# Double-buffering of the Winograd operand preparation, with its loads and sums re-timed across the last output-projection block and the first feed-forward pass

A Trainium2 kernel in Tile, reviewed for correctness before it was run.

## The reference

~~~python
import math
import jax, jax.numpy as jnp
from jax import lax
import numpy as np
D_MODEL = 1024
BATCH = 1
SEQ = 2048
DEPTH = 1
D_MIX = 2 * D_MODEL
HEAD_DIM = 64
A_WIDTH = D_MIX // 4
A_HEADS = A_WIDTH // HEAD_DIM
B_WIDTH = D_MIX // 4
B_HEADS = B_WIDTH // HEAD_DIM
C_WIDTH = D_MIX // 2
C_HEADS = C_WIDTH // HEAD_DIM
CONV_A_WIDTH = 31
GMLP_CHUNK = 128
SSM_STATE = 128
SSM_GROUPS = 2
SSM_CONV = 4
SSD_CHUNK = 128
D_CONV_C = C_WIDTH + 2 * SSM_GROUPS * SSM_STATE
D_IN_PROJ = 2 * A_WIDTH + 2 * B_WIDTH + C_WIDTH + D_CONV_C + C_HEADS
D_FF = 4 * D_MODEL
EPS = 1e-5
kernel_name = "hybrid_conv_gmlp_ssd_trunk"
def rmsnorm(x, g):
    xf = x.astype(jnp.float32)
    y = xf * lax.rsqrt(jnp.mean(xf * xf, axis=-1, keepdims=True) + EPS)
    return (y * g.astype(jnp.float32)).astype(x.dtype)
def head_layernorm(x, g, b, n_heads):
    lead = x.shape[:-1]
    xf = x.astype(jnp.float32).reshape(*lead, n_heads, -1)
    mu = jnp.mean(xf, axis=-1, keepdims=True)
    xc = xf - mu
    var = jnp.mean(xc * xc, axis=-1, keepdims=True)
    y = (xc * lax.rsqrt(var + EPS)).reshape(*lead, -1)
    return (y * g.astype(jnp.float32) + b.astype(jnp.float32)).astype(x.dtype)
def causal_dwconv(x, w, b):
    k, c = w.shape
    y = lax.conv_general_dilated(
        x, w[:, None, :].astype(x.dtype), window_strides=(1,), padding=[(k - 1, 0)],
        dimension_numbers=("NWC", "WIO", "NWC"), feature_group_count=c)
    return y + b.astype(x.dtype)
def conformer_mixer(a_val, a_gate, conv_w, conv_b, ln_g, ln_b):
    h = a_val * jax.nn.sigmoid(a_gate)
    h = causal_dwconv(h, conv_w, conv_b)
    h = head_layernorm(h, ln_g, ln_b, A_HEADS)
    return jax.nn.silu(h)
def gmlp_mixer(u, v, ln_g, ln_b, w_s, b_s):
    u = jax.nn.gelu(u, approximate=False)
    v = jax.nn.gelu(v, approximate=False)
    v = head_layernorm(v, ln_g, ln_b, B_HEADS)
    bsz, s, _ = v.shape
    nc = s // GMLP_CHUNK
    v = v.reshape(bsz, nc, GMLP_CHUNK, B_HEADS, HEAD_DIM)
    mask = jnp.tril(jnp.ones((GMLP_CHUNK, GMLP_CHUNK), dtype=bool))
    w = jnp.where(mask, w_s, jnp.zeros_like(w_s))
    mix = jnp.einsum("hts,bcshp->bcthp", w, v) + b_s.T[:, :, None]
    return (u.reshape(v.shape) * mix).reshape(bsz, s, B_WIDTH)
def ssd_chunked(x, dt, A, B, C):
    bsz, s, h, p = x.shape
    g, n = B.shape[2], B.shape[3]
    hg = h // g
    nc = s // SSD_CHUNK
    l = SSD_CHUNK
    xc = (x * dt[..., None]).reshape(bsz, nc, l, g, hg, p)
    a_cs = jnp.cumsum((dt * A).reshape(bsz, nc, l, g, hg), axis=2)
    Bc = B.reshape(bsz, nc, l, g, n)
    Cc = C.reshape(bsz, nc, l, g, n)
    a_t = jnp.moveaxis(a_cs, 2, -1)
    seg = a_t[..., :, None] - a_t[..., None, :]
    mask = jnp.tril(jnp.ones((l, l), dtype=bool))
    L = jnp.exp(jnp.where(mask, seg, -jnp.inf))
    CB = jnp.einsum("bclgn,bcsgn->bcgls", Cc, Bc)
    y_diag = jnp.einsum("bcghls,bcsghp->bclghp", CB[:, :, :, None] * L, xc)
    decay_states = jnp.exp(a_cs[:, :, -1:] - a_cs)
    states = jnp.einsum("bclgn,bclghp->bcghpn", Bc, xc * decay_states[..., None])
    chunk_decay = jnp.exp(a_cs[:, :, -1])
    def step(carry, inp):
        st, dec = inp
        return carry * dec[..., None, None] + st, carry
    init = jnp.zeros((bsz, g, hg, p, n), x.dtype)
    _, prev = lax.scan(step, init, (jnp.moveaxis(states, 1, 0), jnp.moveaxis(chunk_decay, 1, 0)))
    prev = jnp.moveaxis(prev, 0, 1)
    y_off = jnp.einsum("bclgn,bcghpn->bclghp", Cc, prev) * jnp.exp(a_cs)[..., None]
    return (y_diag + y_off).reshape(bsz, s, h, p)
def mamba2_mixer(z, xbc, dt_raw, conv_w, conv_b, dt_bias, a_log, d_skip, norm_g):
    xbc = jax.nn.silu(causal_dwconv(xbc, conv_w, conv_b))
    xs, Bm, Cm = jnp.split(xbc, [C_WIDTH, C_WIDTH + SSM_GROUPS * SSM_STATE], axis=-1)
    bsz, s, _ = xs.shape
    xs = xs.astype(jnp.float32).reshape(bsz, s, C_HEADS, HEAD_DIM)
    Bm = Bm.astype(jnp.float32).reshape(bsz, s, SSM_GROUPS, SSM_STATE)
    Cm = Cm.astype(jnp.float32).reshape(bsz, s, SSM_GROUPS, SSM_STATE)
    dt = jax.nn.softplus(dt_raw.astype(jnp.float32) + dt_bias.astype(jnp.float32))
    A = -jnp.exp(a_log.astype(jnp.float32))
    y = ssd_chunked(xs, dt, A, Bm, Cm) + d_skip.astype(jnp.float32)[:, None] * xs
    y = y.reshape(bsz, s, C_WIDTH) * jax.nn.silu(z.astype(jnp.float32))
    yg = y.reshape(bsz, s, SSM_GROUPS, -1)
    yg = yg * lax.rsqrt(jnp.mean(yg * yg, axis=-1, keepdims=True) + EPS)
    y = yg.reshape(bsz, s, C_WIDTH) * norm_g.astype(jnp.float32)
    return y.astype(z.dtype)
def setup_inputs(seed: int = 0) -> dict:
    key = jax.random.key(seed)
    ks = jax.random.split(key, 24)
    f32 = jnp.float32
    def nrm(k, shape, scale):
        return jax.random.normal(k, shape, f32) * scale
    dt0 = jnp.exp(jax.random.uniform(ks[13], (DEPTH, C_HEADS), f32) * (math.log(0.1) - math.log(0.001)) + math.log(0.001))
    return {
        "x": nrm(ks[0], (BATCH, SEQ, D_MODEL), 1.0),
        "norm1_g": 1.0 + nrm(ks[1], (DEPTH, D_MODEL), 0.02),
        "w_in": nrm(ks[2], (DEPTH, D_MODEL, D_IN_PROJ), D_MODEL ** -0.5),
        "conv_a_w": nrm(ks[3], (DEPTH, CONV_A_WIDTH, A_WIDTH), CONV_A_WIDTH ** -0.5),
        "conv_a_b": nrm(ks[4], (DEPTH, A_WIDTH), 0.02),
        "ln_a_g": 1.0 + nrm(ks[5], (DEPTH, A_WIDTH), 0.02),
        "ln_a_b": nrm(ks[6], (DEPTH, A_WIDTH), 0.02),
        "ln_b_g": 1.0 + nrm(ks[7], (DEPTH, B_WIDTH), 0.02),
        "ln_b_b": nrm(ks[8], (DEPTH, B_WIDTH), 0.02),
        "w_spatial": nrm(ks[9], (DEPTH, B_HEADS, GMLP_CHUNK, GMLP_CHUNK), GMLP_CHUNK ** -0.5),
        "b_spatial": 1.0 + nrm(ks[10], (DEPTH, B_HEADS, GMLP_CHUNK), 0.1),
        "conv_c_w": nrm(ks[11], (DEPTH, SSM_CONV, D_CONV_C), SSM_CONV ** -0.5),
        "conv_c_b": nrm(ks[12], (DEPTH, D_CONV_C), 0.02),
        "dt_bias": dt0 + jnp.log(-jnp.expm1(-dt0)),
        "a_log": jnp.log(jax.random.uniform(ks[14], (DEPTH, C_HEADS), f32, 1.0, 16.0)),
        "d_skip": 1.0 + nrm(ks[15], (DEPTH, C_HEADS), 0.1),
        "norm_c_g": 1.0 + nrm(ks[16], (DEPTH, C_WIDTH), 0.02),
        "w_out": nrm(ks[17], (DEPTH, D_MIX, D_MODEL), D_MIX ** -0.5),
        "norm2_g": 1.0 + nrm(ks[18], (DEPTH, D_MODEL), 0.02),
        "w_ff1": nrm(ks[19], (DEPTH, D_MODEL, D_FF), D_MODEL ** -0.5),
        "w_ff2": nrm(ks[20], (DEPTH, D_FF, D_MODEL), D_FF ** -0.5),
        "final_g": 1.0 + nrm(ks[21], (D_MODEL,), 0.02),
    }
def reference(x, norm1_g, w_in, conv_a_w, conv_a_b, ln_a_g, ln_a_b, ln_b_g, ln_b_b,
              w_spatial, b_spatial, conv_c_w, conv_c_b, dt_bias, a_log, d_skip, norm_c_g,
              w_out, norm2_g, w_ff1, w_ff2, final_g):
    split_idx = [A_WIDTH, 2 * A_WIDTH, 2 * A_WIDTH + B_WIDTH, 2 * A_WIDTH + 2 * B_WIDTH,
                 2 * A_WIDTH + 2 * B_WIDTH + C_WIDTH, 2 * A_WIDTH + 2 * B_WIDTH + C_WIDTH + D_CONV_C]
    for i in range(DEPTH):
        h = rmsnorm(x, norm1_g[i])
        proj = h @ w_in[i]
        a_val, a_gate, b_u, b_v, z, xbc, dt_raw = jnp.split(proj, split_idx, axis=-1)
        ya = conformer_mixer(a_val, a_gate, conv_a_w[i], conv_a_b[i], ln_a_g[i], ln_a_b[i])
        yb = gmlp_mixer(b_u, b_v, ln_b_g[i], ln_b_b[i], w_spatial[i], b_spatial[i])
        yc = mamba2_mixer(z, xbc, dt_raw, conv_c_w[i], conv_c_b[i], dt_bias[i], a_log[i],
                          d_skip[i], norm_c_g[i])
        x = x + jnp.concatenate([ya, yb, yc], axis=-1) @ w_out[i]
        h = rmsnorm(x, norm2_g[i])
        x = x + jnp.square(jax.nn.relu(h @ w_ff1[i])) @ w_ff2[i]
    return rmsnorm(x, final_g)
_first_inputs = setup_inputs
def setup_inputs(seed=0):
    import zlib
    import numpy as np
    out = dict(_first_inputs(seed))
    spreads = {}
    factors = {'conv_a_b': 6.085,
     'ln_a_g': 8.0,
     'ln_a_b': 8.0,
     'ln_b_g': 8.0,
     'ln_b_b': 8.0,
     'conv_c_b': 3.49,
     'd_skip': 2.77,
     'norm_c_g': 5.148,
     'norm2_g': 3.688,
     'final_g': 2.755}
    for name, (base, spread) in spreads.items():
        noise = np.random.default_rng([zlib.crc32(name.encode()), seed]).standard_normal(out[name].shape)
        drawn = base * np.exp(spread * noise) if base else spread * noise
        out[name] = __import__('jax').numpy.asarray(drawn.astype(out[name].dtype))
    for name, factor in factors.items():
        out[name] = (out[name] * factor).astype(out[name].dtype)
    return out
_narrow_inputs = setup_inputs
def setup_inputs(seed=0):
    out = dict(_narrow_inputs(seed))
    wider = {'ln_a_g': 4.78,
     'ln_a_b': 4.78,
     'ln_b_g': 7.91,
     'ln_b_b': 8.15,
     'b_spatial': 8.88,
     'norm_c_g': 4.0,
     'final_g': 3.12}
    for name, times in wider.items():
        mean = out[name].mean()
        out[name] = (mean + times * (out[name] - mean)).astype(out[name].dtype)
    return out
_drawn_inputs = setup_inputs
def setup_inputs(seed=0):
    import zlib
    import numpy as np
    out = dict(_drawn_inputs(seed))
    spreads = {}
    factors = {}
    for name, (base, spread) in spreads.items():
        noise = np.random.default_rng([zlib.crc32(name.encode()), seed]).standard_normal(out[name].shape)
        drawn = base * np.exp(spread * noise) if base else spread * noise
        out[name] = __import__('jax').numpy.asarray(drawn.astype(out[name].dtype))
    for name, factor in factors.items():
        out[name] = (out[name] * factor).astype(out[name].dtype)
    return out
~~~

## The kernel before

This version passed the check below.

Parts that the change does not touch are left out, as marked.

~~~python
import contextlib
from contextlib import ExitStack
import concourse.bass as bass
import concourse.tile as tile
from concourse import mybir
from concourse.masks import make_identity
from concourse._compat import with_exitstack
F32 = mybir.dt.float32
F32R = mybir.dt.float32r
AF = mybir.ActivationFunctionType
ALU = mybir.AluOpType
PSUM = bass.MemoryType.PSUM
DRAM = bass.MemoryType.DRAM
P = 128
S = 2048
D = 1024
T = 1024
NHALF = S // T
NB = T // 512
KT = D // P
NCH = T // P
EPS = 1e-5
A_OFF, U_OFF, V_OFF, Z_OFF, X_OFF, DT_OFF = 0, 1024, 1536, 2048, 3072, 4608
TAPS_A = 31
TAPS_C = 4
FB = 2
ORDER = ("a0 x8 x10 d0 x0 x1 a1 x2 x3 z0 z1 z2 z3 s0 a2 x9 x11 x4 x5 z4 a3 x6 x7 b0 b1 z5 b2 b3 z6 z7 s1",) * NHALF
RAWB = 4
EVAC, PRI_S, PRI_L, PRI_X = 600, 60, 150, 300
LAG_S, LAG_A1, LAG_A2, LAG_B1, LAG_B2, LAG_N, LAG_DT, LAG_H = 3000, 12000, 5000, 1000, 5000, 5000, 20000, 4000
LAG_I, LAG_E, LAG_X = 16000, 6000, -6000
# ... lines 32 to 38 left out
):
# ... lines 40 to 43 left out
    def pool(stack, name, bufs=1, **kw):
        return stack.enter_context(tc.tile_pool(name=name, bufs=bufs, **kw))
    dram = pool(ctx, "dram", space=DRAM)
    y_d = [dram.tile([2 * D, T], F32, name=f"y_d{h}") for h in range(NHALF)]
    xbc_d = [dram.tile([1536, T], F32, name=f"xbc_d{h}") for h in range(NHALF)]
    zs_d = [dram.tile([D, T], F32, name=f"zs_d{h}") for h in range(NHALF)]
    acs_d = [dram.tile([P, P], F32, name=f"acs_d{h}") for h in range(NHALF)]
    x1_d = [dram.tile([T, D], F32, name=f"x1_d{h}") for h in range(NHALF)]
    h2_d = [dram.tile([D, T], F32, name=f"h2_d{h}") for h in range(NHALF)]
# ... lines 53 to 66 left out
    def hi_lo(name):
        return (opnd.tile([P, 512], F32R, tag="hi", name=f"hi_{name}"),
                opnd.tile([P, 512], F32R, tag="lo", name=f"lo_{name}"))
    ident = const.tile([P, P], F32, name="ident")
    make_identity(nc, ident)
    mhalf = const.tile([P, 16], F32, name="mhalf")
    nc.vector.memset(mhalf, -0.5)
    vecs = const.tile([P, 56], F32, name="vecs")
    N1, N2, NG, CAB, LAG, LAB, LBG, LBB, CCB = 0, 8, 16, 24, 28, 32, 36, 40, 44
    tri = constm.tile([P, P], F32, name="tri")
# ... lines 77 to 79 left out
    ones = constm.tile([P, P], F32, name="ones")
    nc.vector.memset(ones, 1.0)
    cen = constm.tile([P, P], F32, name="cen")
# ... lines 83 to 86 left out
    avg512 = constm.tile([P, 2], F32, name="avg512")
    nc.vector.memset(avg512, 1.0 / 512)
    caw = constm.tile([P, TAPS_A * 4], F32, name="caw")
    ccw = constm.tile([P, TAPS_C * 12], F32, name="ccw")
    dsk = constm.tile([P, 8], F32, name="dsk")
    dtb = constm.tile([P, 16], F32, name="dtb")
    sel = constm.tile([P, 16], F32, name="sel")
# ... lines 94 to 96 left out
    negA = constm.tile([P, 16], F32, name="negA")
    bsp = constm.tile([P, 4, P], F32, name="bsp")
    wsT = constm.tile([P, 8, P], F32, name="wsT")
    def setup_load(rows):
        st = cv.tile([P, P], F32, tag="sm", name="st", bufs=3)
# ... lines 102 to 104 left out
    def setup_tr(st, n, dst):
        tp = psb.tile([P, 512], F32, tag="tr", name="tp")
# ... lines 107 to 110 left out
    def setup_rest():
# ... lines 112 to 120 left out
        dbc = cv.tile([P, 16], F32, tag="v8", name="dbc")
# ... lines 122 to 128 left out
        wsp = cv.tile([P, 8, P], F32, tag="aa", name="wsp", bufs=1)
# ... lines 130 to 138 left out
    def setup_spatial(wsp):
        yield clk.pe + 1500
        for q in range(2):
            tp = psb.tile([P, 512], F32, tag="tr", name="tpw")
# ... lines 143 to 146 left out
        for q in range(2):
            tp = psb.tile([P, 512], F32, tag="tr", name="tpr")
# ... lines 149 to 158 left out
    gens = []
    def V(n, after=0.0):
        clk.dve = max(clk.dve, clk.pe, after) + n / 0.96 + 70
        return clk.dve
    def A(n, after=0.0):
        clk.act = max(clk.act, clk.pe, after) + n / 1.2 + 150
        return clk.act
    def G(n, after=0.0):
        clk.pool = max(clk.pool, clk.pe, after) + n * 2.4 + 200
        return clk.pool
# ... lines 169 to 180 left out
    def finish(keys):
        while any(g[2] in keys for g in gens):
            clk.pe = max(clk.pe, min(g[0] for g in gens if g[2] in keys))
            pump()
    def spawn(gen, key):
        gens.append([clk.pe, gen, key])
    def evac():
        return tc.high_priority(offset=EVAC)
    def split_w(pl, src, nk, ncol, tag, name, rk, bufs=2, rbufs=2, rpl=None):
        hi = pl.tile([P, nk, ncol], F32R, tag=tag + "hi", name=f"whi_{name}", bufs=bufs)
        lo = pl.tile([P, nk, ncol], F32R, tag=tag + "lo", name=f"wlo_{name}", bufs=bufs)
        sv = src.rearrange("(k p) c -> p k c", p=P)
        with evac():
            for k0 in range(0, nk, rk):
                raw = (rpl or pl).tile([P, rk, ncol], F32, tag=tag + "raw", name=f"wraw_{name}_{k0}", bufs=rbufs)
# ... lines 196 to 210 left out
    def load_split(src, name, g=None):
        hi, lo = hi_lo(name)
        raw = const.tile([P, 512], F32, tag="raw", name=f"raw_{name}", bufs=RAWB)
# ... lines 214 to 223 left out
        return hi, lo
    def rstd_of(ss, n, scale, eps_first=True):
        nc.gpsimd.tensor_scalar(ss, ss, scale, EPS, op0=ALU.mult, op1=ALU.add)
        nc.gpsimd.tensor_tensor(ss, ss, mhalf[:, 0:n], op=ALU.pow)
# ... lines 228 to 231 left out
    ystat = constm.tile([P, NHALF * NCH * 2], F32, name="ystat")
    def ssd_load(h, c, g):
# ... lines 234 to 236 left out
        xch = ssd.tile([P, 6, P], F32, tag="xch", name=f"xch_{u}")
# ... lines 238 to 240 left out
        zs = ssd.tile([P, 4, P], F32, tag="zs", name=f"zs_{u}")
        nc.sync.dma_start(zs, zs_d[h].rearrange("(j p) t -> p j t", p=P)[:, 4 * g:4 * g + 4, tok])
        abc = ssd.tile([P, 8, P], F32, tag="abc", name=f"abc_{u}")
# ... lines 244 to 246 left out
    def ssd_s1(w, old):
# ... lines 248 to 251 left out
        tr = psb.tile([P, 512], F32, tag="tr", name=f"tr_{u}")
        nc.tensor.matmul(tr[:, 0:P], bT, cT, start=True, stop=True)
        nc.tensor.transpose(out=tr[:, P:2 * P], in_=bT, identity=ident)
        tx = psb.tile([P, 512], F32, tag="tr", name=f"tx_{u}")
# ... lines 256 to 260 left out
        cbm = ssd.tile([P, P], F32, tag="cbm", name=f"cbm_{u}")
        nc.vector.tensor_mul(cbm, tr[:, 0:P], tri)
        V(P)
        btok = ssd.tile([P, P], F32, tag="btok", name=f"btok_{u}")
        nc.scalar.copy(btok, tr[:, P:2 * P])
        A(P)
        xdt = ssd.tile([P, 512], F32, tag="xdt", name=f"xdt_{u}")
# ... lines 268 to 271 left out
        dec = ssd.tile([P, 16], F32, tag="dec", name=f"dec_{u}")
# ... lines 273 to 277 left out
        xdec = ssd.tile([P, 512], F32, tag="xdec", name=f"xdec_{u}", bufs=1)
# ... lines 279 to 281 left out
        e_t = ssd.tile([P, 8, P], F32, tag="e", name=f"e_{u}")
# ... lines 283 to 290 left out
        if not w["first"]:
            cx = ssd.tile([P, 4, P], F32, tag="cx", name=f"cx_{u}")
# ... lines 293 to 299 left out
    def ssd_s2(w):
        u, g, first, xdt, e_t, cx, xch = w["u"], w["g"], w["first"], w["xdt"], w["e"], w["cx"], w["xch"]
        if not first:
            op = psb.tile([P, 512], F32, tag="st", name=f"op_{u}", bufs=1)
# ... lines 304 to 310 left out
        yp = psb.tile([P, 512], F32, tag="y", name=f"yp_{u}", bufs=1)
# ... lines 312 to 317 left out
        y2 = ssd.tile([P, 4, P], F32, tag="y2", name=f"y2_{u}")
# ... lines 319 to 329 left out
        sq = ssd.tile([P, 4, P], F32, tag="sq", name=f"sq_{u}", bufs=1)
# ... lines 331 to 336 left out
    def ssd_state(w):
        u, g, first = w["u"], w["g"], w["first"]
        if not w["last"]:
            sp = psb.tile([P, 512], F32, tag="st", name=f"sp_{u}", bufs=1)
            nc.tensor.matmul(sp, w["btok"], w["xdec"], start=True, stop=True)
            clk.pe += 858
            if first:
                prev[g] = ssd.tile([P, 512], F32, tag=f"prev{g}", name=f"prev{g}", bufs=1)
# ... lines 345 to 352 left out
    def ssd_s3(w, tr):
        vp = tr[:, 2 * P:2 * P + 2]
        nc.tensor.matmul(vp, w["sq"][:, 0, :], avg512, start=True, stop=True)
        clk.pe += 212
        col = (w["h"] * 2 + w["g"]) * NCH + w["c"]
        nc.scalar.copy(ystat[:, col:col + 1], vp[:, 0:1])
        A(1)
    def ssd_half(h, g):
# ... lines 361 to 364 left out
        for i in range(n + 2):
# ... lines 366 to 372 left out
            with tc.high_priority(offset=PRI_S):
                if i < n:
                    ssd_s1(ws[i], old)
                elif old is not None:
                    ssd_s3(old, psb.tile([P, 512], F32, tag="tr", name=f"vp_{old['u']}"))
# ... lines 378 to 380 left out
    halo_a = constm.tile([P, 4, TAPS_A - 1], F32, name="halo_a")
    halo_c = constm.tile([P, 12, TAPS_C - 1], F32, name="halo_c")
    nc.vector.memset(halo_a, 0.0)
    nc.vector.memset(halo_c, 0.0)
    def norm1_load(h, nb, where):
        xs = []
        ss = constm.tile([P, 4], F32, tag="ss", name=f"ss_{h}_{nb}", bufs=2)
        for i, (pl, tag, n, bufs) in enumerate(where):
            r0 = h * T + nb * 512 + i * P
            parts = []
            junk = cv.tile([P, D], mybir.dt.bfloat16, tag="junk", name=f"junk_{h}_{nb}_{i}", bufs=1)
            for c0 in range(0, D, n):
                xt = pl.tile([P, n], F32, tag=tag, name=f"xt_{h}_{nb}_{i}_{c0}", bufs=bufs)
                nc.sync.dma_start(xt, x2[r0:r0 + P, c0:c0 + n])
                if c0 == 0:
                    nc.scalar.activation(junk[:, 0:n], xt, AF.Square, accum_out=ss[:, i:i + 1])
                else:
                    s2 = constm.tile([P, 1], F32, tag="ssb", name=f"ssb_{h}_{nb}_{i}")
                    nc.scalar.activation(junk[:, c0:c0 + n], xt, AF.Square, accum_out=s2)
                    nc.gpsimd.tensor_add(ss[:, i:i + 1], ss[:, i:i + 1], s2)
                A(n)
# ... lines 402 to 406 left out
            xs.append([parts[k * P // n][:, k * P % n:k * P % n + P] for k in range(KT)])
        return xs
    def norm1_tr(hT, xs, nb):
        hT[nb] = []
        for k in range(KT):
# ... lines 412 to 414 left out
            tp = pl.tile([P, 512], F32, tag=tag, name="tpx")
# ... lines 416 to 425 left out
    def proj(hT, w, n):
# ... lines 427 to 429 left out
        ps = psa.tile([P, 512], F32, tag="mm", name="mm")
# ... lines 431 to 435 left out
        mm3(pairs(), KT)
        return ps
    def centred(src, name):
        with tc.high_priority(offset=PRI_L):
            return centred_(src, name)
    def centred_(src, name):
        pc = psa.tile([P, 512], F32, tag="ln", name=f"pc_{name}")
        for i in range(4):
            nc.tensor.matmul(pc[:, i * P:(i + 1) * P], src[:, i * P:(i + 1) * P], cen, start=True, stop=True)
        clk.pe += 850
        sq = cv.tile([P, 512], F32, tag="sq", name=f"sq_{name}")
        nc.scalar.activation(sq, pc, AF.Square)
        t = A(512)
        v8 = cv.tile([P, 8], F32, tag="v8", name=f"v8_{name}")
        nc.vector.reduce_sum(v8, sq.rearrange("p (q e) -> p q e", e=64), axis=mybir.AxisListType.X)
        V(512, t)
        t = rstd_of(v8, 8, 1.0 / 64)
        nc.vector.tensor_mul(sq.rearrange("p (q e) -> p q e", e=64), pc.rearrange("p (q e) -> p q e", e=64),
                             v8.unsqueeze(2).to_broadcast([P, 8, 64]))
        V(512, t)
        return sq
    a_done = [0]
    def gen_a(h, t, ht):
        while a_done[0] < 4 * h + t:
            yield clk.pe + 1000
        acc = cv.tile([P, T], F32, tag="aa", name=f"ca_{h}_{t}", bufs=1)
# ... lines 462 to 471 left out
        for n in range(NB):
# ... lines 473 to 476 left out
            tp = psa.tile([P, 512], F32, tag="ln", name=f"ta_{h}_{t}_{n}")
# ... lines 478 to 480 left out
            yt = cv.tile([P, 512], F32, tag="yt", name=f"ya_{h}_{t}_{n}")
# ... lines 482 to 485 left out
    def seg_a(h, hT, t):
# ... lines 487 to 489 left out
        ht = cv.tile([P, TAPS_A - 1 + T], F32, tag="ha", name=f"ht_{h}_{t}", bufs=2)
# ... lines 491 to 493 left out
        def gate(n):
            pg = proj(hT, wg, n)
            sgs[n] = cv.tile([P, 512], F32, tag="ev", name=f"sg_{h}_{t}_{n}", bufs=3)
# ... lines 497 to 521 left out
    def gen_b(h, t, n, gv, ug):
# ... lines 523 to 525 left out
        pm = psa.tile([P, 512], F32, tag="ln", name="pm")
        for i in range(4):
            for j in range(2):
                nc.tensor.matmul(pm[64 * j:64 * j + 64, i * P:(i + 1) * P],
                                 vn[:, i * P + 64 * j:i * P + 64 * j + 64], wsT[:, 2 * t + j, :],
                                 start=True, stop=True)
        clk.pe += 8 * 142
        yt = cv.tile([P, 512], F32, tag="yt", name=f"yb_{h}_{t}_{n}")
# ... lines 534 to 540 left out
    def seg_b(h, hT, t):
# ... lines 542 to 544 left out
        for n in range(NB):
            pv = proj(hT, w, n)
            gv = cv.tile([P, 512], F32, tag="gv", name=f"gv_{h}_{t}_{n}", bufs=2)
# ... lines 548 to 552 left out
        for n in range(NB):
            pu = proj(hT, w, n)
            ug = cv.tile([P, 512], F32, tag="ev", name=f"ug_{h}_{t}_{n}", bufs=3)
# ... lines 556 to 569 left out
    def seg_x(h, hT, j):
        w = getw()
        for n in range(NB):
            ps = proj(hT, w, n)
            if n == 0:
                cin = cv.tile([P, TAPS_C - 1 + T], F32, tag="big", name=f"cin_{h}_{j}", bufs=4)
                acc = cv.tile([P, T], F32, tag="big", name=f"cc_{h}_{j}", bufs=4)
# ... lines 577 to 587 left out
    def gen_dt(h, drs):
        yield clk.act + 1500
        td = psa.tile([P, 512], F32, tag="ln", name="td")
        for n in range(NB):
            for i in range(4):
                c = n * 4 + i
                nc.tensor.matmul(td[:, c * 16:c * 16 + 16], drs[n][:, i * P:(i + 1) * P], sel, start=True, stop=True)
        sp = constm.tile([P, P], F32, tag="sp", name=f"sp{h}", bufs=2)
        nc.vector.tensor_add(sp.rearrange("p (c h) -> p c h", h=16), td[:, 0:P].rearrange("p (c h) -> p c h", h=16),
                             dtb.unsqueeze(1).to_broadcast([P, 8, 16]))
        e = cv.tile([P, P], F32, tag="sm", name="e", bufs=3)
        nc.scalar.activation(e, sp, AF.Abs)
        nc.scalar.activation(e, e, AF.Exp, scale=-1.0)
        l = cv.tile([P, P], F32, tag="sm", name="l", bufs=3)
        q = cv.tile([P, P], F32, tag="sm", name="q", bufs=3)
# ... lines 603 to 605 left out
        dz = cv.tile([P, P], F32, tag="sm2", name="dz", bufs=1)
# ... lines 607 to 613 left out
        da = cv.tile([P, P], F32, tag="sm", name="da", bufs=3)
# ... lines 615 to 618 left out
        pa = psa.tile([P, 512], F32, tag="ln", name="pa")
        nc.tensor.matmul(pa[:, 0:P], tri, da, start=True, stop=True)
        acs = constm.tile([P, P], F32, tag="acs", name=f"acs{h}", bufs=2)
        nc.vector.tensor_copy(acs, pa[:, 0:P])
        V(P)
        yield clk.dve + 1500
        pt = psa.tile([P, 512], F32, tag="ln", name="pt")
        nc.tensor.transpose(out=pt[:, 0:P], in_=acs, identity=ident)
        aT = cv.tile([P, P], F32, tag="sm", name="aT", bufs=3)
# ... lines 628 to 630 left out
    def seg_dt(h, hT):
        w = getw()
        drs = []
        for n in range(NB):
            if n == 1:
                finish([("h", 1)])
            ps = psa.tile([P, 512], F32, tag="mm", name="mm")
# ... lines 638 to 644 left out
            dr = cv.tile([P, 512], F32, tag="ev", name=f"dr_{h}_{n}", bufs=3)
# ... lines 646 to 650 left out
    def seg_z(h, hT, j):
        w = getw()
        for n in range(NB):
            ps = proj(hT, w, n)
            if (h, j) == (NHALF - 1, 7):
                zt = ssd.tile([P, 512], F32, tag="e", name=f"zt_{h}_{j}_{n}")
            else:
                zt = cv.tile([P, 512], F32, tag="ev", name=f"zt_{h}_{j}_{n}", bufs=3)
# ... lines 659 to 661 left out
            nc.gpsimd.dma_start(zs_d[h][j * P:(j + 1) * P, n * 512:n * 512 + 512], zt)
    ctx.enter_context(tc.manual_schedule(engines={mybir.EngineType.PE}))
    def wtile(h, off, t, nm):
        return split_w(wp, win[:, off + t * P:off + (t + 1) * P], KT, P, "w", f"{nm}{h}{t}", 4, 2, 3)
    steps = []
    wq = []
# ... lines 668 to 676 left out
    def prefetch():
        if wq:
            h, off, t, nm = wq.pop(0)
            if nm == "d":
                wd = wp.tile([P, KT, 32], F32, tag="whi", name=f"wdt{h}", bufs=2)
# ... lines 682 to 684 left out
            else:
                wpre.append(wtile(h, off, t, nm))
    def getw():
        prefetch()
        return wpre.pop(0)
    mids = []
    def mid():
# ... lines 692 to 694 left out
    BIG = [(cv, "big", D, 4)] * 4
# ... lines 696 to 707 left out
    def load_y(h, kb, n):
        return [load_split(y_d[h][(kb * 8 + k) * P:(kb * 8 + k + 1) * P, n * 512:n * 512 + 512],
                           f"y{h}{kb}{k}{n}", None if kb == 0 else vecs[:, NG + k:NG + k + 1]) for k in range(8)]
    first = [lambda: norm1_load(0, 1, [(ssd, "abc", D, 2)] * 2 + [(ssd, "e", D, 2)] * 2)]
    mids.append(lambda: spawn(setup_rest(), ("u", 0)))
    for i, (h, kind, t) in enumerate(steps):
        hT = hTs[h]
        if kind == "z" and t == 6 and h + 1 < NHALF:
            xs1 = norm1_load(h + 1, 0, BIG)
        if kind == "z" and t == 7:
            if h + 1 < NHALF:
                xs2 = norm1_load(h + 1, 1, [(cv, "ha", D, 2)] * 2 + [(cv, "aa", D, 1), (cv, "gv", 512, 2)])
            mids.append((lambda h=h: next_half(h + 1)) if h + 1 < NHALF else first_y)
        if kind == "a":
            seg_a(h, hT, t)
        elif kind == "b":
            seg_b(h, hT, t)
        elif kind == "d":
            seg_dt(h, hT)
        elif kind == "x":
            seg_x(h, hT, t)
        elif kind == "z":
            seg_z(h, hT, t)
        else:
            finish([("x", h), ("s", h if t else h - 1)])
            spawn(ssd_half(h, t), ("s", h))
            if t == 1 and h + 1 < NHALF:
                finish([("h", 0)])
                spawn(norm1_tr(hTs[h + 1], xs2, 1), ("h", 1))
    finish([("a", 1), ("b", 1), ("x", 1)])
    ph1.close()
    wo = pool(ph2, "wo", bufs=2, side="right", reuse_waits="tile")
    ac = pool(ph2, "ac", bufs=2 * NCH, side="right", reuse_waits="tile")
    r2 = const.tile([P, NHALF * NCH], F32, name="r2")
    ssp = const.tile([P, NHALF * NCH, 4], F32, name="ssp")
    def gen_n2(h, c0, nq, acc):
        last["x1"] = nc.sync.dma_start(
            x1_d[h][c0 * P:(c0 + 2) * P, nq * NQ:(nq + 1) * NQ].rearrange("(c p) d -> p c d", p=P), acc)
        yield clk.dve + LAG_N
        tp = psa.tile([P, 512], F32, tag="ln", name="tn2")
# ... lines 748 to 752 left out
        hs = wo.tile([P, 2, 2 * P], F32, tag="hs", name="hs", bufs=2)
        for kk in range(2):
            nc.scalar.activation(hs[:, kk, :], tp[:, kk * 2 * P:(kk + 1) * 2 * P], AF.Copy,
                                 scale=vecs[:, N2 + 2 * nq + kk:N2 + 2 * nq + kk + 1])
        A(512)
        last["hs"] = nc.gpsimd.dma_start(
            h2_d[h].rearrange("(k p) t -> p k t", p=P)[:, 2 * nq:2 * nq + 2, c0 * P:(c0 + 2) * P], hs)
        col = h * NCH + c0
        for j in range(2):
            junk = wo.tile([P, NQ], mybir.dt.bfloat16, tag="junk", name="junk2", bufs=2)
            nc.scalar.activation(junk, acc[:, j, :], AF.Square, accum_out=ssp[:, col + j, nq:nq + 1])
            A(NQ)
        if nq == 3:
            rr = r2[:, col:col + 2]
            nc.vector.reduce_sum(rr, ssp[:, col:col + 2, :], axis=mybir.AxisListType.X)
            nc.vector.tensor_scalar(rr, rr, 1.0 / D, EPS, op0=ALU.mult, op1=ALU.add)
            nc.vector.reciprocal(rr, rr)
    NQ = 256
    last = {}
    NF = 4 * D // P
    NP = 7
    PREP = [(0, k, c) for k in range(4) for c in (0, 256)] + [("w", k, c) for k in range(5) for c in (0, 256)]
    PREP += [(1, k, c) for k in range(4) for c in (0, 256)] + [("w", k, c) for k in range(5, 16) for c in (0, 256)]
    prepq = [0, 0]
    def prep(load=None, sums=None, after=None):
        n, m = prepq
        if sums and n > m:
            prep_sum(PREP[m], after)
            prepq[1] += 1
        if load and n < len(PREP):
            prep_load(PREP[n], after)
            prepq[0] += 1
    NPAIR = NF // 2
    t_d = [dram.tile([4, D // 2, 512], F32, name=f"t_d{h}") for h in range(NHALF)]
    f_d = [dram.tile([NP, 2 * D, 512], F32, name=f"f_d{h}") for h in range(NHALF)]
    w2t_d = dram.tile([4, 2 * D, D // 2], F32, name="w2t_d")
    TI = {3: 0, 4: 1, 6: 2, 1: 3}
    prp, prt = [], {}
    def behind(ins, other):
        if other is not None:
            tc.add_manual_dep(ins.ins, other.ins.name, mybir.DependencyInfo(
                mybir.DependencyClass.NoSync, mybir.DependencyReason.DATA), reason="order")
    def prep_load(key, after):
        x, k, c = key
        t = prt[key] = prp[0].tile([P, 4, 256], F32, tag="pr", name=f"pr_{x}_{k}{c}", bufs=1)
        for j in range(2):
            src = (wff2[(2 * k + j) * P:(2 * k + j + 1) * P, :] if x == "w" else
                   h2_d[x][(4 * j + k) * P:(4 * j + k + 1) * P, :])
            behind(nc.sync.dma_start(t[:, 2 * j:2 * j + 2, :],
                                     src.rearrange("p (i n) -> p i n", n=512)[:, :, c:c + 256]), after)
    def prep_sum(key, after):
        x, k, c = key
        t = prt.pop(key)
        b11, b12, b21, b22 = (t[:, i, :] for i in range(4))
        behind(nc.gpsimd.tensor_sub(b11, b12, b11), after)
        nc.gpsimd.tensor_sub(b12, b22, b12)
        nc.gpsimd.tensor_sub(b22, b22, b11)
# ... lines 810 to 814 left out
    XS = {}
    def load_xi(h, q):
        pl, bufs = (opnd, KT * NB) if q < 4 else (xb[0], 12)
        out_ = []
        for k in range(4):
            hi = pl.tile([P, 512], F32R, tag="hi", name=f"xhi_{h}_{q}_{k}", bufs=bufs)
            lo = pl.tile([P, 512], F32R, tag="lo", name=f"xlo_{h}_{q}_{k}", bufs=bufs)
            raw = const.tile([P, 512], F32, tag="raw", name=f"xr_{h}_{q}_{k}", bufs=RAWB)
# ... lines 823 to 832 left out
    WR, WS = {}, {}
    def load_w1(h, j):
        blk = {}
        for c in range(2):
            for kh in range(2):
                r = ffa.tile([P, 4, P], F32, tag="raw", name=f"w1_{h}_{j}_{c}{kh}", bufs=8)
                last["w1"] = nc.sync.dma_start(r, wff1[kh * 512:kh * 512 + 512, (2 * j + c) * P:(2 * j + c + 1) * P].rearrange(
                    "(k p) c -> p k c", p=P))
                blk[c, kh] = r
        WR[h, j] = [blk[0, 0], None, blk[0, 1], None, blk[1, 0], None, blk[1, 1]]
    def sum_w1(h, j, q):
        w = WR[h, j]
        a11, a12, a21, a22 = w[0], w[2], w[4], w[6]
        if q == 1:
            w[3], w[1] = [ffa.tile([P, 4, P], F32, tag="s", name=f"ws{i}_{h}_{j}", bufs=4) for i in range(2)]
            nc.gpsimd.tensor_add(w[3], a21, a22)
            nc.gpsimd.tensor_sub(w[1], w[3], a11)
        elif q == 4:
            nc.gpsimd.tensor_sub(a21, a11, a21)
        elif q == 5:
            nc.gpsimd.tensor_sub(w[1], a12, w[1])
            w[5] = w[1]
    def split_w1(h, j, q):
        hi = ffa.tile([P, 4, P], F32R, tag="hi", name=f"w1hi_{h}_{j}_{q}", bufs=5)
        lo = ffa.tile([P, 4, P], F32R, tag="lo", name=f"w1lo_{h}_{j}_{q}", bufs=5)
        split_to(WR[h, j][q], hi, lo)
        WS[h, j, q] = (hi, lo)
    def mm3c(ps, pairs, start, stop=True):
        for i, ((lh, ll), (rh, rl)) in enumerate(pairs):
            last = stop and i == len(pairs) - 1
            nc.tensor.matmul(ps, lh, rh, start=start and i == 0, stop=False, skip_group_check=True)
            nc.tensor.matmul(ps, lh, rl, start=False, stop=False, skip_group_check=True)
            nc.tensor.matmul(ps, ll, rh, start=False, stop=last, skip_group_check=True)
            clk.pe += 3 * 227.0
    def load_wo(h, kb, nq):
        return [split_w((wp, wo)[q], wout[kb * D + q * 512:kb * D + (q + 1) * 512, nq * NQ:(nq + 1) * NQ], 4, NQ, "w",
                        f"o{h}{kb}{nq}{q}", 2, 2, 3, wp) for q in range(2)]
    ys = ynext[0]
# ... lines 871 to 875 left out
    def load_x(h, nq):
        for c in range(0, NCH, 2):
            a = ac.tile([P, 2, NQ], F32, tag="acc", name=f"x1_{h}_{c}_{nq}")
            nc.sync.dma_start(a, x2[h * T + c * P:h * T + (c + 2) * P, nq * NQ:(nq + 1) * NQ].rearrange(
                "(c p) d -> p c d", p=P))
            accs[h, c, nq] = a
    load_x(0, 0)
    for bi, (h, kb) in enumerate(blocks):
        if kb == 1:
            yr = const.tile([P, 2 * NCH], F32, tag="yr", name=f"yr{h}", bufs=2)
            nc.vector.tensor_copy(yr, ystat[:, h * 2 * NCH:(h + 1) * 2 * NCH])
            rstd_of(yr, 2 * NCH, 1.0)
        if bi == len(blocks) - 1:
# ... lines 889 to 891 left out
            ffa = pool(ffst, "ffa", bufs=2, reuse_waits="tile")
            prp.append(pool(ffst, "prp", reuse_waits="tile"))
            ps3 = pool(ctx, "ps3", bufs=4, space=PSUM, reuse_waits="tile")
            finish([("n", 0)])
# ... lines 896 to 905 left out
        for nq in range(4):
            w = wn
            if wq2:
                wn = load_wo(*wq2.pop(0))
            if kb == 0 and nq < 3:
                load_x(h, nq + 1)
            elif kb == 1 and nq == 2 and h + 1 < NHALF:
                load_x(h + 1, 0)
            def operands(k, c):
                y = ys[c // 4][k]
                ts = slice(c % 4 * P, c % 4 * P + P)
                return (y[0][:, ts], y[1][:, ts]), (w[k // 4][0][:, k % 4, :], w[k // 4][1][:, k % 4, :])
            for c0 in range(0, NCH, 2):
                if nq == 3 and c0 == 4:
                    preload(0)
                if bi == len(blocks) - 1:
                    prep(sums=True, after=last.get("hs"))
                    prep(load=True, after=last.get("x1"))
                acc = accs[h, c0, nq]
                ps = psa.tile([P, 512], F32, tag="mm", name="mmo")
                if kb == 0:
                    mm3([[(ps[:, j * NQ:(j + 1) * NQ],) + operands(k, c0 + j) for j in range(2)]
                         for k in range(8)], 8)
                    with evac():
                        nc.vector.tensor_add(acc, acc, ps.rearrange("p (j n) -> p j n", n=NQ))
                    V(512)
                else:
                    ps1 = psa.tile([P, 512], F32, tag="mm", name="mmo1")
                    for g, pg in enumerate((ps, ps1)):
                        mm3([[(pg[:, j * NQ:(j + 1) * NQ],) + operands(4 * g + k, c0 + j) for j in range(2)]
                             for k in range(4)], 4)
                        for j in range(2):
                            c = c0 + j
                            with evac():
                                nc.vector.scalar_tensor_tensor(
                                    acc[:, j, :], pg[:, j * NQ:(j + 1) * NQ],
                                    yr[:, g * NCH + c:g * NCH + c + 1], acc[:, j, :],
                                    op0=ALU.mult, op1=ALU.add)
                            V(NQ)
                    spawn(gen_n2(h, c0, nq, acc), ("n", h))
        preload(1)
        ys = ynew
    prep(sums=True)
    GRP = 2
    LEADW, LEADS, LEAD1, LEADX, LEAD2, LEADB = 7, 5, 3, 9, 3, 16
# ... lines 951 to 953 left out
    PG = (8, 10, 11, 13)
    xb, fwp, ps4 = [], [], []
    def ahead1(n):
        for lead, f in ((LEADW, load_w1), (LEADS, sum_w1), (LEAD1, split_w1)):
            if 0 <= n + lead < len(seq1):
                h, j, q = seq1[n + lead]
                if f is not load_w1:
                    f(h, j, q)
                elif q == 0:
                    f(h, j)
        if 0 <= n + LEADX < len(seq1):
            h, j, q = seq1[n + LEADX]
            if h > 0 and j == 0:
                load_xi(h, q)
    def relu2(src, nm):
        f = fwp[0].tile([P, 512], F32, tag="ft", name=f"f_{nm}", bufs=7)
        nc.scalar.activation(f, src, AF.Relu)
        nc.scalar.activation(f, f, AF.Square)
        return f
    def ff1(n):
        h, j, q = seq1[n]
        nm = f"{h}_{j}"
        if q in (0, 1, 4):
            pp, tag = (ps4[0], "mm2") if q == 4 else (ps3, "mm")
            bank[j, "ababcbc"[q]] = pp.tile([P, 512], F32, tag=tag, name=f"f1{q}_{nm}")
# ... lines 979 to 981 left out
        def acc(tag):
            st[j, tag] = (fwp[0] if tag == "v" else ffa).tile([P, 512], F32, tag=tag, name=f"{tag}_{nm}", bufs=2)
            return st[j, tag]
        def store(i, t, eng):
            eng.dma_start(f_d[h][i, j * P:(j + 1) * P, :], t)
        def fsum(i):
            return fwp[0].tile([P, 512], F32, tag="fs", name=f"fs{i}_{nm}", bufs=6)
        with evac():
            if q == 0:
                nc.scalar.copy(acc("p1"), ps)
            elif q == 1:
                nc.vector.tensor_add(acc("u2"), st[j, "p1"], ps)
            elif q == 2:
                st[j, "f11"] = relu2(ps, "a" + nm)
            elif q == 3:
                nc.vector.tensor_add(acc("v"), st[j, "p1"], ps)
            else:
                t = st[j, ("v", "p1", "u2")[q - 4]]
                nc.vector.tensor_add(t, t, ps)
        if q == 2:
            store(0, st[j, "f11"], nc.scalar)
        elif q == 4:
            st[j, "f22"] = relu2(st[j, "v"], "b" + nm)
            store(6, st[j, "f22"], nc.scalar)
        elif q == 5:
            f11, f22, f21 = st[j, "f11"], st[j, "f22"], relu2(st[j, "p1"], "c" + nm)
            s1, s2 = fsum(0), fsum(1)
            nc.gpsimd.tensor_add(s1, f21, f22)
# ... lines 1010 to 1014 left out
            st[j, "s2"] = s2
        elif q == 6:
            f12 = relu2(st[j, "u2"], "d" + nm)
            store(2, f12, nc.scalar)
            s4 = fsum(3)
            last["f"] = nc.gpsimd.tensor_sub(s4, f12, st[j, "s2"])
            store(5, s4, nc.gpsimd)
    for n in range(-LEADW, 0):
        ahead1(n)
    xbs = ctx.enter_context(ExitStack())
    for n in range(len(seq1)):
        if n == 4:
# ... lines 1027 to 1029 left out
            xb.append(pool(xbs, "xb", bufs=12, side="right", reuse_waits="tile"))
            fwp.append(pool(xbs, "fw", bufs=2, side="right", reuse_waits="tile"))
            ps4.append(pool(ctx, "ps4", bufs=4, space=PSUM, side="right", reuse_waits="tile"))
            for q in (4, 5, 6):
                load_xi(0, q)
        ahead1(n)
        ff1(n)
        g = n % (NP * GRP)
        if g == PG[0]:
            prep(load=True, after=last["w1"])
        elif g == PG[1]:
            prep(sums=True)
        elif g == PG[2]:
            prep(load=True)
        elif g == PG[3]:
            prep(sums=True, after=last["f"])
    xbs.close()
    ffst.close()
    opst.close()
    f2p = pool(ctx, "f2p", reuse_waits="tile")
    ORDER2 = (0, 2, 1, 3, 5, 4, 6)
    seq2 = [(q, h, k) for q in ORDER2 for h in range(NHALF) for k in range(NPAIR)]
    LASTP = len(seq2) - NPAIR
    FA, WB = {}, {}
    def raw2(nm, src):
        r = f2p.tile([P, 512], F32, tag="wr", name=nm, bufs=6)
        nc.sync.dma_start(r, src)
        return r
    def w2_block(kh, dh, j, nm):
        return raw2(f"w2_{nm}_{kh}{dh}", wff2[(2 * j + kh) * P:(2 * j + kh + 1) * P, dh * 512:dh * 512 + 512])
    def split2(r, tag, nm, bufs, n=512):
        hi = f2p.tile([P, n], F32R, tag=tag + "hi", name=f"{tag}hi_{nm}", bufs=bufs)
        lo = f2p.tile([P, n], F32R, tag=tag + "lo", name=f"{tag}lo_{nm}", bufs=bufs)
        split_to(r, hi, lo)
        return hi, lo
    def load_f(u, c0=0, n=4):
        q, h, k = seq2[u]
        ra = const.tile([P, n * P], F32, tag="raw", name=f"fr_{u}_{c0}", bufs=RAWB)
# ... lines 1068 to 1079 left out
    def x1_in(h, th, dh, c):
        t = f2p.tile([P, 512], F32, tag="xin", name=f"xin_{h}_{th}{dh}{c}", bufs=4)
        r0 = (th * 4 + c) * P
        nc.sync.dma_start(t, x1_d[h][r0:r0 + P, dh * 512:dh * 512 + 512])
        return t
    def r2_of(h, th, c):
        i = h * NCH + th * 4 + c
        return r2[:, i:i + 1]
    def residual(t, h, th, dh, c):
        nc.vector.scalar_tensor_tensor(t, t, r2_of(h, th, c), x1_in(h, th, dh, c), op0=ALU.mult, op1=ALU.add)
    def squares(t, h, th, dh, c):
        if (h, th, c) not in ss:
            ss[h, th, c] = f2p.tile([P, 2], F32, tag="ss3", name=f"ss_{h}_{th}{c}", bufs=16)
        junk = f2p.tile([P, 512], mybir.dt.bfloat16, tag="junk", name=f"junk_{h}_{th}{dh}{c}", bufs=2)
        nc.scalar.activation(junk, t, AF.Square, scale=D ** -0.5, accum_out=ss[h, th, c][:, dh:dh + 1])
    def final(h, th, c, halves):
        s_ = ss[h, th, c]
# ... lines 1097 to 1104 left out
    def evict2(h, q, c):
        ps = banks[h][c]
        p1, u2, v, o = (acc2.get((t, h, c)) for t in ("p1", "u2", "v", "o"))
        def acc(tag):
            acc2[tag, h, c] = f2p.tile([P, 512], F32, tag="acc2", name=f"{tag}2_{h}_{c}", bufs=32)
            return acc2[tag, h, c]
        with evac():
            if q == 0:
                nc.scalar.copy(acc("p1"), ps)
            elif q == 2:
                nc.vector.scalar_tensor_tensor(acc("o"), ps, r2_of(h, 0, c), x1_in(h, 0, 0, c),
                                               op0=ALU.mult, op1=ALU.add)
            elif q == 1:
                nc.vector.tensor_add(acc("u2"), p1, ps)
            elif q == 3:
                nc.vector.tensor_add(acc("v"), p1, ps)
            else:
                t, th = ((v, 1), (p1, 0), (u2, 1))[q - 4]
                nc.vector.scalar_tensor_tensor(t, ps, r2_of(h, th, c), t, op0=ALU.mult, op1=ALU.add)
        def rest():
            if q == 1:
                residual(acc2["u2", h, c], h, 1, 0, c)
            elif q == 2:
                squares(acc2["o", h, c], h, 0, 0, c)
            elif q == 3:
                residual(acc2["v", h, c], h, 1, 1, c)
                residual(p1, h, 0, 1, c)
            elif q == 4:
                squares(v, h, 1, 1, c)
            elif q == 5:
                squares(p1, h, 0, 1, c)
                final(h, 0, c, (o, p1))
            elif q == 6:
                squares(u2, h, 1, 0, c)
                final(h, 1, c, (u2, v))
        later.append(rest)
    fg = f2p.tile([P, D], F32, name="fg", bufs=1)
# ... lines 1142 to 1147 left out
    for u in range(LASTP):
# ... lines 1149 to 1154 left out
        else:
            load_w2(u + LEADB)
        if k % 3 == 2 and later:
            later.pop(0)()
        if k == 0 and q in (0, 1, 4):
            pp, tag = (ps4[0], "mm2") if h else (ps3, "mm")
            banks[h] = [pp.tile([P, 512], F32, tag=tag, name=f"f2{q}_{h}_{c}") for c in range(4)]
        ah, al = FA.pop((u, 0))
        for c in range(4):
            ts = slice(c * P, c * P + P)
            mm3c(banks[h][c], [((ah[:, ts], al[:, ts]), WB[q, k])], k == 0 and q in (0, 1, 4), k == NPAIR - 1)
        if k == NPAIR - 1:
            for c in range(4):
# ... lines 1168 to 1171 left out
    for i, (u, c0) in enumerate(tail):
        if i + LEAD2 < len(tail):
            load_f(*tail[i + LEAD2], 2)
        if i % 3 == 2 and later:
            later.pop(0)()
        q, h, k = seq2[u]
# ... lines 1178 to 1186 left out
_INS = ['x', 'norm1_g', 'w_in', 'conv_a_w', 'conv_a_b', 'ln_a_g', 'ln_a_b', 'ln_b_g', 'ln_b_b',
        'w_spatial', 'b_spatial', 'conv_c_w', 'conv_c_b', 'dt_bias', 'a_log', 'd_skip', 'norm_c_g',
        'w_out', 'norm2_g', 'w_ff1', 'w_ff2', 'final_g']
_OUTS = [((1, S, D), 'float32')]
def kernel(**inputs):
    import numpy as _np
    import concourse.bacc as _bacc
    import concourse.tile as _tile
    from concourse import mybir as _mybir
    from concourse.bass_utils import run_bass_kernel_spmd as _run
    nc = _bacc.Bacc("TRN2", target_bir_lowering=False, num_devices=1)
    arrays, args = {}, []
    for name in _INS:
        a = _np.ascontiguousarray(inputs[name])
        arrays[f"in_{name}_dram"] = a
        args.append(nc.dram_tensor(f"in_{name}_dram", a.shape, _mybir.dt.from_np(a.dtype), kind="ExternalInput").ap())
    for i, (shape, dtype) in enumerate(_OUTS):
        dt = _mybir.dt.from_np(_np.dtype(dtype))
        args.append(nc.dram_tensor(f"out_{i}_dram", shape, dt, kind="ExternalOutput").ap())
    with _tile.TileContext(nc) as tc:
        kernel_body(tc, *args)
    r = _run(nc, [arrays], core_ids=[0])
    got = tuple(r.results[0][f"out_{i}_dram"] for i in range(len(_OUTS)))
    return got[0]
~~~

## The change

The change gives the preparation tiles `pr` two slots, so that a load of the next block can run while the previous block is being summed. In the last output-projection block each load is issued ahead of the preceding tile's sum. In the first feed-forward pass two loads go out together at `g == 8`, and their sums are placed at quieter points of the Pool queue, behind `last["f"]` and `last["s3"]`. Space is recovered by cutting `junk` to one slot and `fs` to four.

~~~diff
--- before.py
+++ after.py
@@ -758,9 +758,9 @@
         last["hs"] = nc.gpsimd.dma_start(
             h2_d[h].rearrange("(k p) t -> p k t", p=P)[:, 2 * nq:2 * nq + 2, c0 * P:(c0 + 2) * P], hs)
         col = h * NCH + c0
         for j in range(2):
-            junk = wo.tile([P, NQ], mybir.dt.bfloat16, tag="junk", name="junk2", bufs=2)
+            junk = wo.tile([P, NQ], mybir.dt.bfloat16, tag="junk", name="junk2", bufs=1)
             nc.scalar.activation(junk, acc[:, j, :], AF.Square, accum_out=ssp[:, col + j, nq:nq + 1])
             A(NQ)
         if nq == 3:
             rr = r2[:, col:col + 2]
@@ -793,9 +793,9 @@
             tc.add_manual_dep(ins.ins, other.ins.name, mybir.DependencyInfo(
                 mybir.DependencyClass.NoSync, mybir.DependencyReason.DATA), reason="order")
     def prep_load(key, after):
         x, k, c = key
-        t = prt[key] = prp[0].tile([P, 4, 256], F32, tag="pr", name=f"pr_{x}_{k}{c}", bufs=1)
+        t = prt[key] = prp[0].tile([P, 4, 256], F32, tag="pr", name=f"pr_{x}_{k}{c}", bufs=2)
         for j in range(2):
             src = (wff2[(2 * k + j) * P:(2 * k + j + 1) * P, :] if x == "w" else
                    h2_d[x][(4 * j + k) * P:(4 * j + k + 1) * P, :])
             behind(nc.sync.dma_start(t[:, 2 * j:2 * j + 2, :],
@@ -847,9 +847,9 @@
             w[3], w[1] = [ffa.tile([P, 4, P], F32, tag="s", name=f"ws{i}_{h}_{j}", bufs=4) for i in range(2)]
             nc.gpsimd.tensor_add(w[3], a21, a22)
             nc.gpsimd.tensor_sub(w[1], w[3], a11)
         elif q == 4:
-            nc.gpsimd.tensor_sub(a21, a11, a21)
+            last["s3"] = nc.gpsimd.tensor_sub(a21, a11, a21)
         elif q == 5:
             nc.gpsimd.tensor_sub(w[1], a12, w[1])
             w[5] = w[1]
     def split_w1(h, j, q):
@@ -918,10 +918,11 @@
             for c0 in range(0, NCH, 2):
                 if nq == 3 and c0 == 4:
                     preload(0)
                 if bi == len(blocks) - 1:
-                    prep(sums=True, after=last.get("hs"))
-                    prep(load=True, after=last.get("x1"))
+                    prep(load=True, after=last["x1"])
+                    if prepq[0] > 1:
+                        prep(sums=True, after=last["hs"])
                 acc = accs[h, c0, nq]
                 ps = psa.tile([P, 512], F32, tag="mm", name="mmo")
                 if kb == 0:
                     mm3([[(ps[:, j * NQ:(j + 1) * NQ],) + operands(k, c0 + j) for j in range(2)]
@@ -984,9 +985,9 @@
             return st[j, tag]
         def store(i, t, eng):
             eng.dma_start(f_d[h][i, j * P:(j + 1) * P, :], t)
         def fsum(i):
-            return fwp[0].tile([P, 512], F32, tag="fs", name=f"fs{i}_{nm}", bufs=6)
+            return fwp[0].tile([P, 512], F32, tag="fs", name=f"fs{i}_{nm}", bufs=4)
         with evac():
             if q == 0:
                 nc.scalar.copy(acc("p1"), ps)
             elif q == 1:
@@ -1034,16 +1035,15 @@
                 load_xi(0, q)
         ahead1(n)
         ff1(n)
         g = n % (NP * GRP)
-        if g == PG[0]:
-            prep(load=True, after=last["w1"])
-        elif g == PG[1]:
-            prep(sums=True)
-        elif g == PG[2]:
-            prep(load=True)
-        elif g == PG[3]:
+        if g == 8:
+            for _ in range(2):
+                prep(load=True, after=last["w1"])
+        elif g == 13:
             prep(sums=True, after=last["f"])
+        elif g == 4 and n > 13:
+            prep(sums=True, after=last["s3"])
     xbs.close()
     ffst.close()
     opst.close()
     f2p = pool(ctx, "f2p", reuse_waits="tile")
~~~

## The check

The check is the build for the chip, then a run in the instruction-level simulator with its race detector on. The run must end, and the outputs must be finite and agree with the reference within bounds. The ways it can end:

A. it passes
B. a data race: two accesses to the same memory (SBUF, PSUM or DRAM) that nothing orders, a PSUM bank conflict among them
C. a semaphore race: a wait that different increments can meet, or an increment or clear that is not ordered with a wait and can change what the wait sees
D. deadlock or hang: instructions wait on each other for ever, whether the build finds the cycle, the simulator stops, or the run times out
E. NaN or inf turns up in an output or on the way
F. wrong values: finite, but they differ from the reference by more than the check allows
G. a read of memory that was never written or still holds another tile's data, or an access out of bounds
H. the build refuses the kernel: no space, an operand or instruction that the hardware rules do not allow, or a check of the builder such as low-precision accumulation
I. the chip stops the program with an error

## The review, before the run

**Preparation counts (highest risk).** `prepq` holds the loads and sums issued, and each `prep` call advances either by at most one per flag. `PREP` has 8 + 10 + 8 + 22 = 48 entries. Every entry needs both a load and a sum, because `prep_sum` is where the transformed blocks are formed; its store lines are not shown.

- Last block: 4 `nq` × 4 `c0` gives 16 trips. `prep(load=True, after=last["x1"])` runs 16 times. The sum is guarded by `prepq[0] > 1` and runs 15 times. The trailing `prep(sums=True)` makes 16, so the state is [16, 16].
- First feed-forward pass: `seq1` should hold 2 halves × 16 pairs × 7 products = 224 entries, which is 16 groups of `NP * GRP` = 14.
  - Loads: two at `g == 8` in every group gives 32, ending at 48.
  - Sums at `g == 13`: 16.
  - Sums at `g == 4 and n > 13`: groups 1 to 15 only, so 15.
  - The total is 16 + 16 + 15 = 47.

The second load of group *i* is summed at `n = 14(i+1) + 4`. For the last group that is n = 228, but the loop ends at 223. `xbs.close()` and `ffst.close()` follow at once, with no trailing `prep(sums=True)`. The old schedule summed twice inside each group, at 10 and 13, and reached 48.

The entry left over is `PREP[47]` = ("w", 15, 256). Its tile is loaded but never transformed or stored. In `w2t_d`, rows 1920–2047 and columns 256–511 of all four planes therefore have no writer.

`TI` lists products 1, 3, 4 and 6 as taking transformed weights. In the second pass, `seq2` reaches k = 15 for each of them. `ORDER2` starts (0, 2, 1, …), so product 1 is the first to read the hole. Never-written memory is NaN in the simulator. It passes through `raw2` and `split2` into `mm3c`, then into `u2` and the output. This place deserves the least trust, and no visible line closes it.

**Slots of `pr`.** Load i reuses the slot of i−2. In the block, sum i−2 is issued one trip before load i. In the pass, the pair loaded at 14i+8 is summed at 14i+13 and 14i+18, both before the next loads at 14i+22. Safe.

**Order of the h = 1 transforms.** Entries 18–25 belong to `h2_d[1]`. Entry 25 is summed at n = 74. `load_xi(1, q)` starts at 112 − `LEADX` = 103, so `t_d[1]` is written earlier in the code. Safe.

**Manual edges.** At n = 18, `last["s3"]` was set by `sum_w1` for `seq1[23]`, whose q is 4. At n = 13, `last["f"]` was set by the `ff1(13)` just issued. `last["x1"]` and `last["hs"]` exist because `finish([("n", 0)])` ran first. All edges point forward on one queue, so no cycle appears.

**`fs` at four slots.** Two pairs interleave: s1, s2 for each at q = 5, then s4 at q = 6. Only the two s2 tiles must live until q = 6, and the others go free after their stores. Slots come from a free pool, so s4 of the first pair can take a released slot. A strict rotation would have it wait on the first pair's s1, which goes free after its store. The deadlock risk here is small.

**`junk` at one slot.** Both writers are ScalarE and nothing reads the values. The framework orders the rewrite. Safe.

**Space.** `pr` grows by 4 KiB per partition. `fs` returns 4 KiB during the pass, and `junk` returns 512 B beforehand. The Trainium skill ("SBUF — State Buffer") puts usable space at about 208 KiB per partition. Pool totals are partly hidden, so a refusal is possible but unlikely.

**Numerics.** The arithmetic on the blocks that are prepared is unchanged.

Chances: A 0.04, B 0.02, C 0.01, D 0.04, E 0.51, F 0.05, G 0.27, H 0.05, I 0.01.
Forecast: E

## The result

The version produced NaN or inf.

~~~text
NonfiniteError: w2t_d_8405 has 32768 nan elements, 50%
~~~

## The repair

A later version passed the same check. Against the failing version:

~~~diff
--- before.py
+++ after.py
@@ -765,20 +765,20 @@
         if nq == 3:
             rr = r2[:, col:col + 2]
             nc.vector.reduce_sum(rr, ssp[:, col:col + 2, :], axis=mybir.AxisListType.X)
             nc.vector.tensor_scalar(rr, rr, 1.0 / D, EPS, op0=ALU.mult, op1=ALU.add)
             nc.vector.reciprocal(rr, rr)
     NQ = 256
     last = {}
     NF = 4 * D // P
     NP = 7
-    PREP = [(0, k, c) for k in range(4) for c in (0, 256)] + [("w", k, c) for k in range(5) for c in (0, 256)]
-    PREP += [(1, k, c) for k in range(4) for c in (0, 256)] + [("w", k, c) for k in range(5, 16) for c in (0, 256)]
+    PREP = [(0, k, c) for k in range(4) for c in (0, 256)] + [("w", k, c) for k in range(6) for c in (0, 256)]
+    PREP += [(1, k, c) for k in range(4) for c in (0, 256)] + [("w", k, c) for k in range(6, 16) for c in (0, 256)]
     prepq = [0, 0]
     def prep(load=None, sums=None, after=None):
         n, m = prepq
         if sums and n > m:
             prep_sum(PREP[m], after)
             prepq[1] += 1
         if load and n < len(PREP):
             prep_load(PREP[n], after)
             prepq[0] += 1
@@ -1030,24 +1030,26 @@
             psa_stack.close()
             xb.append(pool(xbs, "xb", bufs=12, side="right", reuse_waits="tile"))
             fwp.append(pool(xbs, "fw", bufs=2, side="right", reuse_waits="tile"))
             ps4.append(pool(ctx, "ps4", bufs=4, space=PSUM, side="right", reuse_waits="tile"))
             for q in (4, 5, 6):
                 load_xi(0, q)
         ahead1(n)
         ff1(n)
         g = n % (NP * GRP)
-        if g == 8:
+        if g == 8 or n == 0:
             for _ in range(2):
                 prep(load=True, after=last["w1"])
         elif g == 13:
             prep(sums=True, after=last["f"])
-        elif g == 4 and n > 13:
+        elif n == 6:
+            prep(sums=True)
+        elif g == 4:
             prep(sums=True, after=last["s3"])
     xbs.close()
     ffst.close()
     opst.close()
     f2p = pool(ctx, "f2p", reuse_waits="tile")
     ORDER2 = (0, 2, 1, 3, 5, 4, 6)
     seq2 = [(q, h, k) for q in ORDER2 for h in range(NHALF) for k in range(NPAIR)]
     LASTP = len(seq2) - NPAIR
     FA, WB = {}, {}
~~~

## Which parts matter

Each of these was run through the same check:

- only the part of the repair at lines 774 to 775 (from `PREP = [(0, k, c) for k in range(4) for c in (0, 256)] + [("w", k, c) `) of the failing version: produced NaN or inf, as before
- only the part of the repair at lines 1039 to 1039 (from `if g == 8:`) of the failing version: produced NaN or inf, as before
- only the part of the repair at lines 1044 to 1044 (from `elif g == 4 and n > 13:`) of the failing version: produced NaN or inf, as before
- the repair without its part at lines 774 to 775 (from `PREP = [(0, k, c) for k in range(4) for c in (0, 256)] + [("w", k, c) `) of the failing version: passed the check
- the repair without its part at lines 1039 to 1039 (from `if g == 8:`) of the failing version: produced NaN or inf, as before
- the repair without its part at lines 1044 to 1044 (from `elif g == 4 and n > 13:`) of the failing version: produced NaN or inf, as before

## Why

**The fault.** The new schedule in the feed-forward loop issues one sum fewer than loads. `prep` advances `prepq` by at most one load and one sum per call, and each entry of `PREP` needs both. `PREP` has 8 + 10 + 8 + 22 = 48 entries.

In the last output-projection block there are 16 trips, so `prep(load=True, after=last["x1"])` issues 16 loads. The sum under `if prepq[0] > 1:` is skipped on the first trip and runs 15 times. The `prep(sums=True)` after the blocks makes 16, so the feed-forward loop starts with `prepq` at [16, 16].

The line that fills `seq1` is left out. With 2 halves, 16 pairs and 7 products it holds 224 entries, or 16 groups of 14. The two loads at `if g == 8:` come to 32 and bring the loads to 48. `elif g == 13:` gives 16 sums. `elif g == 4 and n > 13:` gives 15, because group 0 is excluded. That makes 16 + 31 = 47 sums.

Each group's second tile is summed in the following group, at `g == 4`. The last group has no following group, and `xbs.close()` and `ffst.close()` come with no further sum. The entry left over is `PREP[47]`, which is ("w", 15, 256).

**How the message follows.** 32768 is 128 × 256, and 50% makes the region read 65536 elements, which is 128 × 512. That is the shape of a `raw2` tile. A read of the last 128-row block of one plane of `w2t_d` therefore finds columns 0 to 255 written by ("w", 15, 0) and columns 256 to 511 never written. The simulator fills such memory with NaN, and the tool names `w2t_d` itself.

**The repair.** Two parts cure the fault together:

- `if g == 8 or n == 0:` issues two loads at the start of the loop, so `prepq` becomes [18, 16].
- Line 1044 becomes `elif n == 6:` and `elif g == 4:`. These add sums at n = 4 and n = 6, which find the two early tiles waiting.

Sums then reach 19 after group 0 and gain two per group to 47 after group 14. Number 48 falls at n = 214. Loads reach 48 at group 14, and the calls beyond 48 do nothing. The missing block is now computed and stored, so this is a cure and not a silenced check.

The runs of parts agree:

- The loads at n = 0 alone leave 31 sums in the loop, so the count is still 47.
- The new sums alone are called at n = 4 and n = 6 with `prepq` at [16, 16], where `n > m` is false. They do nothing, so the count is again 47.
- Leaving out either of these two parts fails for the same reasons.

The `PREP` reordering has nothing to do with the fault. Alone it still gives NaN, since ("w", 15, 256) stays last, and the repair passes without it.

A smaller repair would be one `prep(sums=True)` after the loop and before `xbs.close()` (not run).

**Not settled.** The message does not say which product's read came first. `ORDER2` and `TI` suggest product 1, but the body of `load_w2` is left out. The store lines of `prep_sum` are left out too, so the place of the hole is inferred from the shapes and the count.

## On a chip

Yes, it would do harm. By the code, the missing block is never computed on a chip either, so the second feed-forward product would use whatever bytes that DRAM region held, giving wrong values or NaN, unless they happened to be the right ones, without any stop in the kernel itself. What those bytes would be is not shown.

## The review in hindsight

The review was right in both cause and letter. The deciding step was to total the calls over both regions instead of only checking that tiles and slots matched: "The total is 16 + 16 + 15 = 47" against 48 entries. It then found where the missing sum would have fallen, "that is n = 228, but the loop ends at 223", and named the entry ("w", 15, 256) and the columns 256–511. The tool's 32768 elements at 50% are those columns in a 128 × 512 read.

Comparing with the old schedule, which "summed twice inside each group", showed that the change had carried one sum across the group boundary and lost it at the end.

The review followed the NaN on through `mm3c` to the output. The message names `w2t_d` itself, so the failure was reported at the memory with the hole; this does not alter the letter. Its 0.27 on G fits the hole being a never-written read as well; the review does not give its reason.

## What to carry to other kernels

When a change moves the consumer of a queued item into a later trip than its producer, count producers and consumers over the whole loop, including the first and last trips. A guard such as `n > 13` that skips the first trip's consumer needs a matching drain after the loop, or early producers together with the consumer calls that take them; the early loads alone, with the guard kept, still failed here. Adding consumer calls does nothing when the queue is empty at that moment: here the extra sums helped only together with the extra early loads.
